# Row scaling of the normalised memory input moved from the Vector engine to the Scalar engine, with its own semaphore

A Trainium2 kernel in raw Bass, reviewed for correctness before it was run.

## The reference

~~~python
import math
import jax, jax.numpy as jnp
from jax import lax
import numpy as np
D_MODEL = 1024
BATCH = 1
SEQ = 512
DEPTH = 2
N_A_LAYERS = DEPTH // 2
N_B_LAYERS = DEPTH - N_A_LAYERS
CONV_WIDTH = 31
FOX_HEADS = 16
FOX_HEAD_DIM = D_MODEL // FOX_HEADS
MEM_LEN = 256
MEM_HEADS = 4
MEM_HEAD_DIM = D_MODEL // MEM_HEADS
D_FF = 4 * D_MODEL
Q_BLOCK = 128
RMS_EPS = 1e-6
LN_EPS = 1e-5
def rmsnorm(x, g):
    xf = x.astype(jnp.float32)
    y = xf * lax.rsqrt(jnp.mean(xf * xf, axis=-1, keepdims=True) + RMS_EPS)
    return (y * g.astype(jnp.float32)).astype(x.dtype)
def layernorm(x, g, b):
    xf = x.astype(jnp.float32)
    mu = jnp.mean(xf, axis=-1, keepdims=True)
    var = jnp.mean(jnp.square(xf - mu), axis=-1, keepdims=True)
    y = (xf - mu) * lax.rsqrt(var + LN_EPS)
    return (y * g.astype(jnp.float32) + b.astype(jnp.float32)).astype(x.dtype)
def conformer_conv(h, w_pw1, b_pw1, w_dw, b_dw, ln_g, ln_b, w_pw2, b_pw2):
    u = h @ w_pw1 + b_pw1
    a, gate = jnp.split(u, 2, axis=-1)
    u = a * jax.nn.sigmoid(gate)
    u = lax.conv_general_dilated(
        u, w_dw[:, None, :].astype(u.dtype),
        window_strides=(1,), padding=[(CONV_WIDTH - 1, 0)],
        dimension_numbers=("NWC", "WIO", "NWC"),
        feature_group_count=D_MODEL) + b_dw
    u = jax.nn.silu(layernorm(u, ln_g, ln_b))
    return u @ w_pw2 + b_pw2
def fox_attention(h, w_q, w_o, k, v, c_bhs):
    B, S, _ = h.shape
    nb = S // Q_BLOCK
    q = (h @ w_q).reshape(B, nb, Q_BLOCK, FOX_HEADS, FOX_HEAD_DIM).transpose(1, 0, 2, 3, 4)
    c_q = c_bhs.reshape(B, FOX_HEADS, nb, Q_BLOCK).transpose(2, 0, 1, 3)
    key_pos = jnp.arange(S)
    scale = 1.0 / math.sqrt(FOX_HEAD_DIM)
    def block(args):
        qi, ci, i = args
        s = jnp.einsum("bqhd,bkhd->bhqk", qi, k).astype(jnp.float32) * scale
        s = s + (ci[..., :, None] - c_bhs[:, :, None, :])
        q_pos = i * Q_BLOCK + jnp.arange(Q_BLOCK)
        mask = key_pos[None, :] <= q_pos[:, None]
        s = jnp.where(mask[None, None], s, -jnp.inf)
        p = jax.nn.softmax(s, axis=-1)
        return jnp.einsum("bhqk,bkhd->bqhd", p.astype(v.dtype), v)
    out = lax.map(block, (q, c_q, jnp.arange(nb)))
    out = out.transpose(1, 0, 2, 3, 4).reshape(B, S, D_MODEL)
    return out @ w_o
def memory_cross_attention(h, mem_n, w_q, w_k, w_v, w_o):
    B, S, _ = h.shape
    q = (h @ w_q).reshape(B, S, MEM_HEADS, MEM_HEAD_DIM)
    k = (mem_n @ w_k).reshape(B, MEM_LEN, MEM_HEADS, MEM_HEAD_DIM)
    v = (mem_n @ w_v).reshape(B, MEM_LEN, MEM_HEADS, MEM_HEAD_DIM)
    s = jnp.einsum("bshd,bmhd->bhsm", q, k).astype(jnp.float32) / math.sqrt(MEM_HEAD_DIM)
    p = jax.nn.softmax(s, axis=-1)
    o = jnp.einsum("bhsm,bmhd->bshd", p.astype(v.dtype), v).reshape(B, S, D_MODEL)
    return o @ w_o
def sqrelu_mlp(h, w1, w2):
    return jnp.square(jax.nn.relu(h @ w1)) @ w2
def first_inputs(seed: int = 0) -> dict:
    key = jax.random.key(seed)
    ks = iter(jax.random.split(key, 40))
    def nrm(shape, scale):
        return jax.random.normal(next(ks), shape, jnp.float32) * scale
    def gain(shape):
        return 1.0 + nrm(shape, 0.05)
    D = D_MODEL
    return {
        "x": nrm((BATCH, SEQ, D), 1.0),
        "mem": nrm((BATCH, MEM_LEN, D), 1.0),
        "norm_mix_g": gain((DEPTH, D)),
        "norm_mem_g": gain((DEPTH, D)),
        "norm_memsrc_g": gain((DEPTH, D)),
        "norm_ff_g": gain((DEPTH, D)),
        "mem_wq": nrm((DEPTH, D, D), D ** -0.5),
        "mem_wk": nrm((DEPTH, D, D), D ** -0.5),
        "mem_wv": nrm((DEPTH, D, D), D ** -0.5),
        "mem_wo": nrm((DEPTH, D, D), 0.5 * D ** -0.5),
        "ff_w1": nrm((DEPTH, D, D_FF), D ** -0.5),
        "ff_w2": nrm((DEPTH, D_FF, D), 0.5 * D_FF ** -0.5),
        "conv_pw1_w": nrm((N_A_LAYERS, D, 2 * D), D ** -0.5),
        "conv_pw1_b": nrm((N_A_LAYERS, 2 * D), 0.02),
        "conv_dw_w": nrm((N_A_LAYERS, CONV_WIDTH, D), CONV_WIDTH ** -0.5),
        "conv_dw_b": nrm((N_A_LAYERS, D), 0.02),
        "conv_ln_g": gain((N_A_LAYERS, D)),
        "conv_ln_b": nrm((N_A_LAYERS, D), 0.02),
        "conv_pw2_w": nrm((N_A_LAYERS, D, D), 0.5 * D ** -0.5),
        "conv_pw2_b": nrm((N_A_LAYERS, D), 0.02),
        "kv_norm_g": gain((D,)),
        "kvf_w": nrm((D, 2 * D + FOX_HEADS), D ** -0.5),
        "fgate_b": 3.0 + nrm((FOX_HEADS,), 0.5),
        "fox_wq": nrm((N_B_LAYERS, D, D), D ** -0.5),
        "fox_wo": nrm((N_B_LAYERS, D, D), 0.5 * D ** -0.5),
        "final_norm_g": gain((D,)),
    }
def first_block(x, mem, norm_mix_g, norm_mem_g, norm_memsrc_g, norm_ff_g,
              mem_wq, mem_wk, mem_wv, mem_wo, ff_w1, ff_w2,
              conv_pw1_w, conv_pw1_b, conv_dw_w, conv_dw_b, conv_ln_g, conv_ln_b,
              conv_pw2_w, conv_pw2_b,
              kv_norm_g, kvf_w, fgate_b, fox_wq, fox_wo, final_norm_g):
    B, S, D = x.shape
    k = v = c_bhs = None
    for l in range(DEPTH):
        if l == N_A_LAYERS:
            hk = rmsnorm(x, kv_norm_g)
            kvf = hk @ kvf_w
            k = kvf[..., :D].reshape(B, S, FOX_HEADS, FOX_HEAD_DIM)
            v = kvf[..., D:2 * D].reshape(B, S, FOX_HEADS, FOX_HEAD_DIM)
            log_f = jax.nn.log_sigmoid((kvf[..., 2 * D:] + fgate_b).astype(jnp.float32))
            c_bhs = jnp.cumsum(log_f, axis=1).transpose(0, 2, 1)
        h = rmsnorm(x, norm_mix_g[l])
        if l < N_A_LAYERS:
            a = l
            x = x + conformer_conv(h, conv_pw1_w[a], conv_pw1_b[a], conv_dw_w[a], conv_dw_b[a],
                                   conv_ln_g[a], conv_ln_b[a], conv_pw2_w[a], conv_pw2_b[a])
        else:
            bl = l - N_A_LAYERS
            x = x + fox_attention(h, fox_wq[bl], fox_wo[bl], k, v, c_bhs)
        h = rmsnorm(x, norm_mem_g[l])
        mem_n = rmsnorm(mem, norm_memsrc_g[l])
        x = x + memory_cross_attention(h, mem_n, mem_wq[l], mem_wk[l], mem_wv[l], mem_wo[l])
        h = rmsnorm(x, norm_ff_g[l])
        x = x + sqrelu_mlp(h, ff_w1[l], ff_w2[l])
    return rmsnorm(x, final_norm_g)
N_MIXERS = 2
N_HEADS = 16
HEAD_DIM = D_MODEL // N_HEADS
CONV_WIDTH_2 = 3
BRANCHES = ((128, 1), (512, 4), (2048, 16))
NUM_BUCKETS = 32
MAX_DISTANCE = 2048
D_FF_2 = ((8 * D_MODEL // 3 + 255) // 256) * 256
EPS = 1e-6
NEG_INF = -1e30
def rms_norm(x, g):
    xf = x.astype(jnp.float32)
    y = xf * lax.rsqrt(jnp.mean(xf * xf, axis=-1, keepdims=True) + EPS)
    return (y * g.astype(jnp.float32)).astype(x.dtype)
def t5_bucket(dist):
    exact = NUM_BUCKETS // 2
    df = jnp.maximum(dist, 1).astype(jnp.float32)
    large = exact + (jnp.log(df / exact) / math.log(MAX_DISTANCE / exact)
                     * (NUM_BUCKETS - exact)).astype(jnp.int32)
    large = jnp.minimum(large, NUM_BUCKETS - 1)
    return jnp.where(dist < exact, dist, large)
def short_conv_mixer(h, w_in, conv_k, w_out):
    b, c, u = jnp.split(h @ w_in, 3, axis=-1)
    y = lax.conv_general_dilated(
        c * u, conv_k[:, None, :].astype(u.dtype),
        window_strides=(1,), padding=[(CONV_WIDTH_2 - 1, 0)],
        dimension_numbers=("NWC", "WIO", "NWC"),
        feature_group_count=D_MODEL)
    return (b * y) @ w_out
def dilated_branch(q, k, v, rel_bias, window, dilation):
    bsz, seq, nh, dh = q.shape
    blk = window // dilation
    L = seq // dilation
    nb = -(-L // blk)
    Lp = nb * blk
    def sub(t):
        t = t.reshape(bsz, L, dilation, nh, dh).transpose(0, 2, 1, 3, 4)
        t = jnp.pad(t, ((0, 0), (0, 0), (0, Lp - L), (0, 0), (0, 0)))
        return t.reshape(bsz, dilation, nb, blk, nh, dh)
    def with_prev(t):
        prev = jnp.pad(t, ((0, 0), (0, 0), (1, 0), (0, 0), (0, 0), (0, 0)))[:, :, :-1]
        return jnp.concatenate([prev, t], axis=3)
    qb = sub(q)
    kk = with_prev(sub(k))
    vv = with_prev(sub(v))
    s = jnp.einsum("brnqhd,brnkhd->brnhqk", qb, kk,
                   preferred_element_type=jnp.float32) * (HEAD_DIM ** -0.5)
    qi = jnp.arange(blk)[:, None]
    ki = jnp.arange(2 * blk)[None, :]
    rel = qi + blk - ki
    band = (rel >= 0) & (rel <= blk)
    valid_start = (jnp.arange(nb)[:, None, None] > 0) | (ki >= blk)[None]
    mask = band[None] & valid_start
    bias = rel_bias[t5_bucket(jnp.clip(rel, 0) * dilation)]
    s = s + bias.transpose(2, 0, 1).astype(jnp.float32)
    s = jnp.where(mask[:, None], s, NEG_INF)
    lse = jax.nn.logsumexp(s, axis=-1)
    p = jnp.exp(s - lse[..., None])
    o = jnp.einsum("brnhqk,brnkhd->brnqhd", p.astype(v.dtype), vv,
                   preferred_element_type=jnp.float32)
    o = o.reshape(bsz, dilation, Lp, nh, dh)[:, :, :L]
    o = o.transpose(0, 2, 1, 3, 4).reshape(bsz, seq, nh, dh)
    lse = lse.transpose(0, 1, 2, 4, 3).reshape(bsz, dilation, Lp, nh)[:, :, :L]
    lse = lse.transpose(0, 2, 1, 3).reshape(bsz, seq, nh)
    return o, lse
def dilated_attention_mixer(h, w_qkv, w_out, rel_bias):
    bsz, seq, _ = h.shape
    qkv = (h @ w_qkv).reshape(bsz, seq, 3, N_HEADS, HEAD_DIM)
    q, k, v = qkv[:, :, 0], qkv[:, :, 1], qkv[:, :, 2]
    outs, lses = [], []
    for window, dilation in BRANCHES:
        o, l = dilated_branch(q, k, v, rel_bias, window, dilation)
        outs.append(o)
        lses.append(l)
    alpha = jax.nn.softmax(jnp.stack(lses, axis=0), axis=0)
    o = jnp.sum(alpha[..., None] * jnp.stack(outs, axis=0), axis=0)
    return o.reshape(bsz, seq, D_MODEL).astype(h.dtype) @ w_out
def swiglu(h, w_gate, w_up, w_down):
    return (jax.nn.silu(h @ w_gate) * (h @ w_up)) @ w_down
def second_inputs(seed: int = 0) -> dict:
    key = jax.random.key(seed)
    ks = jax.random.split(key, 14)
    n_conv = (DEPTH + 1) // 2
    n_attn = DEPTH // 2
    f32 = jnp.float32
    nrm = lambda k, shape, scale: jax.random.normal(k, shape, f32) * scale
    return {
        "x": nrm(ks[0], (BATCH, SEQ, D_MODEL), 1.0),
        "mix_norm": 1.0 + nrm(ks[1], (DEPTH, D_MODEL), 0.05),
        "ffn_norm": 1.0 + nrm(ks[2], (DEPTH, D_MODEL), 0.05),
        "final_norm": 1.0 + nrm(ks[3], (D_MODEL,), 0.05),
        "conv_w_in": nrm(ks[4], (n_conv, D_MODEL, 3 * D_MODEL), D_MODEL ** -0.5),
        "conv_kernel": nrm(ks[5], (n_conv, CONV_WIDTH_2, D_MODEL), CONV_WIDTH_2 ** -0.5),
        "conv_w_out": nrm(ks[6], (n_conv, D_MODEL, D_MODEL), D_MODEL ** -0.5),
        "attn_w_qkv": nrm(ks[7], (n_attn, D_MODEL, 3 * D_MODEL), D_MODEL ** -0.5),
        "attn_w_out": nrm(ks[8], (n_attn, D_MODEL, D_MODEL), D_MODEL ** -0.5),
        "rel_bias": nrm(ks[9], (NUM_BUCKETS, N_HEADS), 0.2),
        "ffn_w_gate": nrm(ks[10], (DEPTH, D_MODEL, D_FF_2), D_MODEL ** -0.5),
        "ffn_w_up": nrm(ks[11], (DEPTH, D_MODEL, D_FF_2), D_MODEL ** -0.5),
        "ffn_w_down": nrm(ks[12], (DEPTH, D_FF_2, D_MODEL), D_FF_2 ** -0.5),
    }
def second_block(x, mix_norm, ffn_norm, final_norm, conv_w_in, conv_kernel, conv_w_out,
              attn_w_qkv, attn_w_out, rel_bias, ffn_w_gate, ffn_w_up, ffn_w_down):
    for i in range(DEPTH):
        h = rms_norm(x, mix_norm[i])
        j = i // N_MIXERS
        if i % N_MIXERS == 0:
            x = x + short_conv_mixer(h, conv_w_in[j], conv_kernel[j], conv_w_out[j])
        else:
            x = x + dilated_attention_mixer(h, attn_w_qkv[j], attn_w_out[j], rel_bias)
        h = rms_norm(x, ffn_norm[i])
        x = x + swiglu(h, ffn_w_gate[i], ffn_w_up[i], ffn_w_down[i])
    return rms_norm(x, final_norm)
def setup_inputs(seed=0):
    out = dict(first_inputs(seed))
    for name, value in second_inputs(seed + 1).items():
        if name != "x":
            out[name + "_2"] = value
    return out
def reference(
    x, mem, norm_mix_g, norm_mem_g, norm_memsrc_g, norm_ff_g, mem_wq, mem_wk, mem_wv, mem_wo,
    ff_w1, ff_w2, conv_pw1_w, conv_pw1_b, conv_dw_w, conv_dw_b, conv_ln_g, conv_ln_b,
    conv_pw2_w, conv_pw2_b, kv_norm_g, kvf_w, fgate_b, fox_wq, fox_wo, final_norm_g, mix_norm_2,
    ffn_norm_2, final_norm_2, conv_w_in_2, conv_kernel_2, conv_w_out_2, attn_w_qkv_2,
    attn_w_out_2, rel_bias_2, ffn_w_gate_2, ffn_w_up_2, ffn_w_down_2,
):
    x = first_block(
        x, mem, norm_mix_g, norm_mem_g, norm_memsrc_g, norm_ff_g, mem_wq, mem_wk, mem_wv,
        mem_wo, ff_w1, ff_w2, conv_pw1_w, conv_pw1_b, conv_dw_w, conv_dw_b, conv_ln_g,
        conv_ln_b, conv_pw2_w, conv_pw2_b, kv_norm_g, kvf_w, fgate_b, fox_wq, fox_wo,
        final_norm_g,
    )
    return second_block(
        x, mix_norm_2, ffn_norm_2, final_norm_2, conv_w_in_2, conv_kernel_2, conv_w_out_2,
        attn_w_qkv_2, attn_w_out_2, rel_bias_2, ffn_w_gate_2, ffn_w_up_2, ffn_w_down_2,
    )
_drawn_inputs = setup_inputs
def setup_inputs(seed=0):
    import zlib
    import numpy as np
    out = dict(_drawn_inputs(seed))
    spreads = {}
    factors = {'norm_mem_g': 8.0,
     'norm_memsrc_g': 6.78,
     'conv_pw1_b': 4.607,
     'conv_ln_b': 5.295,
     'kv_norm_g': 3.771,
     'rel_bias_2': 3.053}
    for name, (base, spread) in spreads.items():
        noise = np.random.default_rng([zlib.crc32(name.encode()), seed]).standard_normal(out[name].shape)
        drawn = base * np.exp(spread * noise) if base else spread * noise
        out[name] = __import__('jax').numpy.asarray(drawn.astype(out[name].dtype))
    for name, factor in factors.items():
        out[name] = (out[name] * factor).astype(out[name].dtype)
    return out
~~~

## The kernel before

This version passed the check below.

Parts that the change does not touch are left out, as marked.

~~~python
from contextlib import ExitStack, contextmanager
import numpy as np
import concourse.bass as bass
from concourse import mybir
P = 128
F32 = mybir.dt.float32
F32R = mybir.dt.float32r
ALU = mybir.AluOpType
ACT = mybir.ActivationFunctionType
AX_X = mybir.AxisListType.X
D = 1024
S = 512
DC = D // P
TB = S // P
MEM = 256
MB = MEM // P
D_FF = 4 * D
D_FF2 = 2816
TAPS = 31
PAD = TAPS - 1
DVE_PAIRS = 3
CONV_PE = dict(psum_read=2)
ACC = 0
UNIT_A, UNIT_B, UNIT_C = 2, 4, 6
TURN_UNIT = (UNIT_C, UNIT_A)
MEAN, VARIANCE = ACC, ACC + 1
KV = dict(tiles=4, part_hi=2, part_lo=2)
ROUNDS = [(0, 5), (5, 5), (10, 5), (15, 5), (20, 4), (24, 4)]
PE_TAPS = 28
LATE_TAPS = dict(step=2 * (TAPS - PE_TAPS) + 1)
HEADS, HEAD_DIM = 16, 64
MEM_HEADS, MEM_HEAD_DIM = 4, 256
BUCKETS, MAX_DISTANCE = 32, 2048
BRANCHES = ((128, 1), (512, 4), (2048, 16))
RMS_EPS, LN_EPS = 1e-6, 1e-5
MASKED = -2.0 ** 100
EVEN, ODD = 0, 1
PAIRS = HEADS // 2
SCORED = (0, 2, 3, 1)
SHIFTED = ((EVEN, 0), (ODD, 3), (EVEN, 3), (ODD, 2), (ODD, 0), (EVEN, 2), (ODD, 1), (EVEN, 1))
EXPD = ((EVEN, 0), (ODD, 3), (ODD, 2), (ODD, 0), (EVEN, 3), (ODD, 1), (EVEN, 1), (EVEN, 2))
SUMMED = ((ODD, 2), (ODD, 0), (EVEN, 0), (EVEN, 2))
NORMED = ((ODD, 2), (ODD, 3), (ODD, 0), (ODD, 1), (EVEN, 1), (EVEN, 2), (EVEN, 3), (EVEN, 0))
TURNED = ((ODD, 1), (ODD, 0), (EVEN, 1), (EVEN, 0))
TURNED_KEYS = ((0,), (1, 3, 2))
TURNED_COLS = ((0, 512), (512, 1280))
WO_AHEAD = 2
LATE_PAIR = 4
SLOTS = 4
COLS = 512
GCOLS = 640
SBUF_BASE = 16640
GROUP = {
    "relu2": dict(psum_read=2, t_ready=2, part_hi=2, part_lo=2),
    "gate": dict(psum_read=2, gated=1, t_ready=1, part_hi=1, part_lo=1),
    "glu": dict(psum_read=2, gated=1, t_ready=1),
    "glu_split": dict(psum_read=2, gated=1, t_ready=1, part_hi=1, part_lo=1),
    "cu": dict(psum_read=2, step=4),
    "bmul": dict(psum_read=2, t_ready=2, part_hi=2, part_lo=2),
    "proj": dict(psum_read=2, part_hi=2, part_lo=2),
    "rows": dict(psum_read=2),
    "add": dict(psum_read=2),
}
CLOSING = dict(psum_read=4, bank_done=3, squared=4, step=3, part_hi=4)
LAST_TURNS = ((0, 0), (1, 0), None, (2, 0), (0, 1), (1, 1), (3, 0), (2, 1), (3, 1))
STATS = dict(pe_side=1, act_side=1, rstd_ready=1)
STATS_SPLIT = dict(pe_side=1, act_side=2, step=1, rstd_ready=1)
MEM_ROWS = dict(act_side=3, step=3)
MEM_TURN = dict(pe_side=2, part_hi=2, part_lo=2)
PARTIAL_SUMS = (1, 2, 2)
LN_CENTRED = dict(pe_side=1, step=7, squared=4)
LN_SUM = dict(pe_side=1, act_side=1)
LN_SCALED = dict(rstd_ready=1, step=4, gated=4, part_hi=4, part_lo=4)
GATES_SPLIT = dict(act_side=1, step=2)
GATES = dict(pe_side=1, psum_read=2)
GATES_SUM = dict(act_side=3, step=3)
COLUMNS = dict(pe_side=1, step=1)
TWO_NORMS = dict(pe_side=2, act_side=2, rstd_ready=5)
PROLOGUE = dict(pe_side=1, step=1)
TURN_X = dict(pe_side=1)
FIRST_LO = dict(taken=2, part_lo=1)
ROWS = dict(pe_side=2, step=3)
WARM, WARM_BETWEEN = 6, 2
def prep_counts(first, n, split=True, squares=True, last=False, twice=False):
    c = {}
    if split:
# ... lines 87 to 94 left out
VECTORS = {}
# ... lines 96 to 106 left out
def distance_tables():
# ... lines 108 to 121 left out
    return onehot, np.tile(logcount[None, :], (HEADS, 1))
# ... lines 123 to 176 left out
def schedule(b, e):
# ... lines 178 to 194 left out
    def add(src, rhs, gain=None, tiles=4, fresh=True, bias=None, row0=0, split=True,
            last=False, twice=None, after=None, since=0):
        for g in range(2):
# ... lines 198 to 208 left out
            if gain is not None:
                do("prep", prep_counts(2 * g, 2, split, last=last, twice=twice is not None), gain, 2 * g, 2, split,
                   last=last, twice=twice)
    def keys(layer, g, unit, **kw):
        do("kv", KV, f"mem_wk{layer}", g, "km", unit, **kw)
    def values(layer, g, unit, **kw):
        do("kv", KV, f"mem_wv{layer}", g, "vm", unit, **kw)
    def mem_attention(layer, next_gain):
        normed("proj", f"mem_wq{layer}", "h", "q", scale=MEM_HEAD_DIM ** -0.5)
        groups("proj", f"mem_wq{layer}", "h", "q", g=1, scale=MEM_HEAD_DIM ** -0.5, early="mem", layer=layer)
        do("attend", attention_counts("mem"), "mem")
        add(f"mem_wo{layer}", "q", gain=next_gain, fresh=False, after="mem")
    def ff(layer, next_gain, twice=None):
        up, down = f"ff_w1{layer}", f"ff_w2{layer}"
        rounds = D_FF // D
# ... lines 224 to 234 left out
        add(down, "mid", gain=next_gain, row0=(rounds - 1) * D, twice=twice)
    def swiglu(layer, next_gain, last=False):
        src, down = f"glu2{layer}", f"down2{layer}"
        normed("gate", src, "h", "mid", n=4)
# ... lines 239 to 243 left out
        add(down, "mid", gain=next_gain, tiles=rest, row0=2 * D, split=not last, last=last)
    def gain(name, layer=0):
        return VECTORS[name] + DC * layer
    def glu(g, gate, value, kind="glu", **kw):
# ... lines 248 to 255 left out
            done = PARTIAL_SUMS[p] if k + m == TAPS else 0
            do("conv", dict(step=2 * m + done), p, k, m)
    do("prologue", PROLOGUE)
    for half in range(2):
        pairs = (2 * half, 2 * half + 1)
        for p in pairs:
            do("turn_x", TURN_X, p)
            do("first_hi", dict(part_hi=1), gain("norm_mix_g"), p)
            do("first_lo", FIRST_LO, gain("norm_mix_g"), p)
        do("first_tiles", {}, 2 * half + 1, 1)
        for p in pairs:
            do("first_squares", dict(squared=1), p)
            do("first_sum", dict(step=2 if p else 1), p)
        do("first_tiles", {}, 2, 1 - half)
    summed = b.count["step"]
    do("rows", ROWS)
    rows_read = b.count["step"]
    normed("glu", "pw1", "h", first_group=True, summed=summed, units=(ACC, UNIT_A))
    mem_scaled = b.count["step"]
    taps(2)
    do("split_next", {}, 0, 1)
    do("mem_turn", MEM_TURN, 1, 0)
    do("split_next", {}, 1, 1)
    taps(7)
    do("mem_turn", MEM_TURN, 1, 1)
    taps(2)
    glu(1, UNIT_B, UNIT_C, free=((step, rows_read),), split_done=2, turn_layer=1,
        turn_free=((t_ready, 0), (part_lo, -2)), mem_scaled=mem_scaled)
    do("tables_out", {})
    taps(5)
    keys(1, 0, UNIT_A, free=((part_lo, 0),))
    taps(8)
    keys(1, 1, UNIT_B, free=((psum_read, -1),))
    taps(14)
    glu(2, UNIT_C, UNIT_A, free=((t_ready, 0), (part_lo, -2)))
    taps(5)
    do("diag_hi_first", {})
    values(1, 0, UNIT_B, free=((part_lo, 0),))
    do("diag_lo_first", {})
    taps(7)
    values(1, 1, UNIT_C, free=((psum_read, -1),))
    taps(2)
    do("split_next", {}, 0, 1)
    do("mem_turn", MEM_TURN, 0, 0)
    do("split_next", {}, 1, 1)
    do("keys_out", {}, -2)
    taps(7)
    do("mem_turn", MEM_TURN, 0, 1)
    taps(2)
    glu(3, UNIT_A, UNIT_B, "glu_split", free=((t_ready, 0), (part_lo, -6)), split_done=2, turn_layer=0,
        turn_free=((part_lo, -4), (part_lo, -2)), mem_scaled=mem_scaled)
    taps(3)
    keys(0, 0, UNIT_C, free=((part_lo, -1),), out_first=True)
    taps(7)
    keys(0, 1, UNIT_A, free=((psum_read, -1),))
    taps(DVE_PAIRS * TAPS)
    do("late_taps", LATE_TAPS)
    do("conv_pe", CONV_PE)
    do("ln_centred", LN_CENTRED)
    values(0, 0, UNIT_A, free=((part_lo, 0),))
    do("ln_sum", LN_SUM)
    do("ln_scaled", LN_SCALED)
    values(0, 1, UNIT_C, free=((part_lo, -8),), ahead=False)
    b.parity = 0
    add("pw2", "mid", gain=gain("norm_mem_g"), bias="conv_pw2_b", since=KV["part_lo"])
    do("skew", {})
    mem_attention(0, gain("norm_ff_g"))
    ff(0, gain("kv_norm_g"))
    do("gates_load", {})
# ... lines 325 to 358 left out
def build_in(nc, A, out, ctx):
    def sem(name):
        return ctx.enter_context(nc.semaphore(name))
    KB = 1024
# ... lines 363 to 370 left out
    R_X, R_H, R_MID = region(16 * KB), region(32 * KB), region(32 * KB)
    R_ST, R_W = region(16 * KB), region(32 * KB)
# ... lines 373 to 382 left out
    R_ACC = region(2 * KB)
    R_RSTD = region(2 * KB)
# ... lines 385 to 415 left out
    WID = 1280
# ... lines 417 to 430 left out
    ps = ctx.enter_context(nc.psum_tensor("ps", [P, 8, S], F32))
    negc_dram = nc.dram_tensor("negc_dram", (HEADS, S), F32, kind="Internal").ap()
    g_dram = nc.dram_tensor("g_dram", (HEADS, GCOLS), F32, kind="Internal").ap()
    skew_dram = nc.dram_tensor("skew_dram", (HEADS, P * GCOLS), F32, kind="Internal").ap()
    keys_dram = nc.dram_tensor("keys_dram", (P, 8 * D), F32, kind="Internal").ap()
    onehot, logcount = distance_tables()
    onehot_c = nc.inline_tensor(onehot, "onehot_c").ap()
    logcount_c = nc.inline_tensor(logcount, "logcount_c").ap()
    tile_loaded = [sem(f"tile_loaded{i}") for i in range(SLOTS)]
    tile_hi, tile_lo = sem("tile_hi"), sem("tile_lo")
    tiles_used = sem("tiles_used")
    bank_done = sem("bank_done")
    psum_read = sem("psum_read")
    t_ready = sem("t_ready")
    gated = sem("gated")
    part_hi, part_lo = sem("part_hi"), sem("part_lo")
    squared = sem("squared")
    step = sem("step")
    pe_side, act_side = sem("pe_side"), sem("act_side")
    rstd_ready = sem("rstd_ready")
    scaled = sem("scaled")
    consts = sem("consts")
    tap_parts, diag_hi, diag_lo = sem("tap_parts"), sem("diag_hi"), sem("diag_lo")
    diag_used = sem("diag_used")
    keys_out, keys_back = sem("keys_out"), sem("keys_back")
    rows_in, gain_in, mem_in = sem("rows_in"), sem("gain_in"), sem("mem_in")
    x_in = [sem(f"x_in{p}") for p in range(4)]
    taken = sem("taken")
    g_out, skewed, gates_in, negc_out, stored = (sem(n) for n in ("g_out", "skewed", "gates_in", "negc_out", "stored"))
    table_in = [sem(f"table_in{i}") for i in range(4)]
    scored, shifted, maxed, expd = (sem(n) for n in ("scored", "shifted", "maxed", "expd"))
    summed, turned = sem("summed"), sem("turned")
    normed_p, normed_last = sem("normed"), sem("normed_last")
    turned_hi, turned_lo, weighed = sem("turned_hi"), sem("turned_lo"), sem("weighed")
    copied_first, copied_rest = sem("copied_first"), sem("copied_rest")
    out_hi, out_lo = sem("out_hi"), sem("out_lo")
    def column(j):
        return vec[:, j:j + 1]
    def squares_at(p):
# ... lines 470 to 478 left out
    TILES = dry.count["tiles"]
# ... lines 480 to 511 left out
    ROWS_IN = 16 * (len(row_loads) - 1)
    FIRST_ROWS = rows[0][2]
    block = ctx.enter_context(nc.Block())
    @block.sync
    def _(sp):
# ... lines 517 to 536 left out
        for layer in range(2):
# ... lines 538 to 540 left out
            src_of[f"down2{layer}"] = plain(A["ffn_w_down_2"][layer])
        def group(kind, src, g, rhs, dst, fresh, tiles, row0=0, first_group=False, after=None, **_):
            nonlocal stage_at
            for j in range(tiles):
# ... lines 545 to 561 left out
        def output():
            for i in range(TB - 1):
                sp.wait_ge(t_ready, b.at("t_ready", i + 1))
                sp.wait_ge(gated, b.at("gated", i + 1))
                sp.dma_start(out[0, i * P:(i + 1) * P, :], xnat[:, i, :]).then_inc(stored, 16)
# ... lines 567 to 576 left out
    def _(pool):
# ... lines 578 to 611 left out
        def attend(kind):
            offs, widths, _keys, _pt = attention_shape(kind)
            if kind == "mem":
                for h in range(MEM_HEADS):
                    for i in range(TB - 1):
                        pool.wait_ge(summed, b.at("summed", TB * h + i + 1))
                        row, n = prob_m[h % 2][:, offs[i]:offs[i] + widths[i]], 4 * (h % 2) + i
                        pool.tensor_scalar(row, row, small[:, 24 + n:25 + n], None, ALU.mult).then_inc(normed_p, 1)
                    if MEM_HEADS - 3 <= h < MEM_HEADS - 1:
                        tile(h - (MEM_HEADS - 3))
# ... lines 622 to 631 left out
            for j in range(WO_AHEAD, 4):
                tile(j)
        def kv(src, g, dst, unit, **_):
            group("kv", src, g, "hm", dst, False, KV["tiles"])
        schedule(b, dict(group=group, kv=kv, diag_lo_first=diag_lo_first, conv_pe=conv_pe, attend=attend))
    @block.tensor
    def _(pe):
        b = Book(pe)
        unit_sems = {"step": step, "psum_read": psum_read, "t_ready": t_ready, "part_lo": part_lo}
        def wait_free(free):
            for name, at in free:
                pe.wait_ge(unit_sems[name], at if at > 0 else b.at(name, at))
        attention = None
        def sums(bank, of=acc):
            pe.matmul(ps[:, bank, :], ones[:, :], of[:, :], start=True, stop=True).then_inc(pe_side, 1)
        def group(kind, src, g, rhs, dst, fresh, tiles, stats=False, rows=None, width=S, settled=False,
                  columns=False, since=0, two_norms=False, early=None,
                  layer=0, after=None, first_group=False, summed=None, units=None, free=None,
                  turn_free=None, turn_layer=0, mem_scaled=0, closing=False, **_):
            r_hi, r_lo = operand[rhs]
            base, banks = 4 * b.parity, banks_of(b, units)
            nonlocal attention
            if free is None:
                pe.wait_ge(psum_read, b.at("psum_read", -2))
            else:
                wait_free(free)
            for j in range(tiles):
                if turn_free and j in (1, 3):
                    wait_free(turn_free[j // 2:j // 2 + 1])
                    turn_memory(turn_layer, j // 2, mem_scaled)
                if first_group and j == 1:
                    turn_pair(2)
                    turn_pair(3)
                if first_group and j == 3:
                    turn_rows()
                if early and j == 2:
                    pe.wait_ge(psum_read, b.at("psum_read"))
                    pe.wait_ge(part_lo, b.at("part_lo"))
                    if layer:
                        pe.wait_ge(keys_back, 64)
                    if early == "fox":
                        pe.wait_ge(consts, 3)
                    if early == "mem":
                        attention = attention_steps(4 - base)
                        attention[0](0)
                    else:
                        attention = pair_steps(early, 4 - base)
                        for i in SCORED[0:3]:
# ... lines 680 to 753 left out
            if stats:
                pe.wait_ge(act_side, b.at("act_side", 1 if first_group else 2))
            if two_norms:
                pe.wait_ge(act_side, b.at("act_side", 1))
# ... lines 758 to 792 left out
            pe.wait_ge(gain_in, 16)
            pe.transpose(ps[:, 2, 0:FIRST_ROWS], vrow[0:FIRST_ROWS, 0, :], ident[0:FIRST_ROWS, 0:FIRST_ROWS]).then_inc(pe_side, 1)
        def turn_x(p):
            if p < 2:
                turn_pair(p)
                warm(WARM_BETWEEN)
        def turn_rows():
            pe.wait_ge(part_lo, 4)
            pe.wait_ge(taken, 8)
            pe.wait_ge(rows_in, ROWS_IN)
            for r in range(4):
                n = min(P, n_rows - r * P)
                last = pe.transpose(ps[:, 7, r * P:r * P + n], vrow[0:n, r, :], ident[0:n, 0:n])
            last.then_inc(pe_side, 1)
            for c, n in ((0, S), (S, GCOLS - S)):
                last = pe.matmul(ps[0:HEADS, 5 + c // S, 0:n], relb[:, :], onehot_sb[:, c:c + n],
                                 start=True, stop=True)
            last.then_inc(pe_side, 1)
        def turn_memory(layer, half, mem_scaled):
            pe.wait_ge(step, mem_scaled)
            for c in range(4 * half, 4 * half + 4):
                for i in range(MB):
                    o = (c % 2) * MEM + i * P
                    last = pe.transpose(ps[:, TURN_UNIT[layer] + c // 2 % 2, o:o + P], memn[:, i, c * P:(c + 1) * P], ident[:, :])
                if c % 2:
                    last.then_inc(pe_side, 1)
        def kv(src, g, dst, unit, free=(), **_):
            wait_free(free)
            for j in range(KV["tiles"]):
                slot, _v = loaded_at(b, j)
                pe.wait_ge(tile_lo, b.at("tiles", j + 1))
                for a in range(2):
                    k = 2 * j + a
                    for n in range(4 if dst == "km" else MB):
                        packed = dst == "km" and n % 2
                        c = slice(n * P, (n + 1) * P)
                        if dst == "km":
                            to = ps[:, unit + n // 2, n % 2 * MEM:n % 2 * MEM + MEM]
# ... lines 831 to 996 left out
        def output():
            halves = (4 * b.parity, 4 - 4 * b.parity)
            sums_bank = halves[0] + TB - 1
            def turn(i, half):
                for a in range(4):
                    last = pe.transpose(ps[:, halves[half] + i, a * P:(a + 1) * P],
# ... lines 1003 to 1029 left out
    def _(act):
        b = Book(act)
        def split_tiles(first, n):
            for m in range(first, first + n):
# ... lines 1034 to 1037 left out
                act.wait_ge(tiles_used, b.at("tiles", m - SLOTS + 1))
                act.activation(w_hi[:, slot], stage[:, slot], ACT.Copy).then_inc(tile_hi, 1)
        def root(bank, eps, to=rstd):
            act.activation(to[:, :], ps[:, bank, :], ACT.Sqrt, scale=1.0 / D, bias=eps_col(eps)).then_inc(act_side, 1)
# ... lines 1042 to 1045 left out
        def group(kind, src, g, rhs, dst, fresh, tiles, at=0, stats=False, rows=None, width=S, ahead=True,
# ... lines 1047 to 1054 left out
            if stats and not first_group:
                act.wait_ge(step, b.at("step"))
                act.activation(sum_hi[:, :], acc[:, :], ACT.Copy).then_inc(act_side, 1)
            if early in ("fox", "dil"):
                load_tables, exps, _turned, _out = pair_steps(early, 4 - 4 * b.parity)
# ... lines 1060 to 1076 left out
            if stats:
                act.wait_ge(pe_side, b.at("pe_side", 1))
                root(4 - 4 * b.parity, RMS_EPS)
            if first_group:
                split_tiles(SLOTS, 1)
                mem_rows(STATS["act_side"])
                split_tiles(SLOTS + 1, tiles - 2)
            if two_norms:
                act.wait_ge(pe_side, b.at("pe_side", 2))
                root(4 - 4 * b.parity, RMS_EPS, acc)
                act.wait_ge(rstd_ready, b.at("rstd_ready", 3))
                act.activation(rstd[:, :], rstd[:, :], ACT.Sqrt, scale=1.0 / D, bias=eps_col(RMS_EPS)).then_inc(act_side, 1)
            if kind in ("glu", "glu_split"):
                act.wait_ge(psum_read, b.at("psum_read", 1))
                for a in range(2):
                    last = act.activation(t[:, a, :], t[:, a, :], ACT.Sigmoid,
                                          bias=column(VECTORS["conv_pw1_b"] + DC + 2 * at + a))
                last.then_inc(gated, 1)
            if kind == "glu_split":
                act.wait_ge(t_ready, b.at("t_ready", 1))
                act.activation(u_hi[:, :, PAD:PAD + S], t[:, 0:2, :], ACT.Copy).then_inc(part_hi, 1)
            if kind == "gate":
                act.wait_ge(psum_read, b.at("psum_read", 1))
                act.activation(t[:, 0:2, :], t[:, 0:2, :], ACT.Silu).then_inc(gated, 1)
                act.wait_ge(t_ready, b.at("t_ready", 1))
                act.activation(mid_hi[:, 2 * at:2 * at + 2, :], t[:, 2:4, :], ACT.Copy).then_inc(part_hi, 1)
            if kind in ("relu2", "bmul"):
                for a in range(2):
                    act.wait_ge(t_ready, b.at("t_ready", a + 1))
                    act.activation(mid_hi[:, 4 * at + 2 * a:4 * at + 2 * a + 2, :], t[:, 2 * a:2 * a + 2, :],
                                   ACT.Copy).then_inc(part_hi, 1)
            if early == "mem":
                exps, norm_last, _turned, _out = attention_steps(4 - 4 * b.parity)
                for i in range(TB):
                    exps(0, i)
                norm_last(0)
            if early in ("fox", "dil"):
                for eo, i in EXPD:
                    exps(0, eo, i)
            if kind == "proj":
                for a, (to, frm) in enumerate(proj_parts(dst, 0, at, width)):
                    act.wait_ge(psum_read, b.at("psum_read", a + 1))
                    act.activation(to, frm, ACT.Copy).then_inc(part_hi, 1)
            if early == "mem":
                split_tiles(SLOTS + WO_AHEAD, tiles - WO_AHEAD)
            elif ahead and not early:
                split_tiles(SLOTS + tiles - 1, 1)
        def kv(src, g, dst, unit, ahead=True, out_first=False, **_):
# ... lines 1125 to 1129 left out
            for a, to in enumerate(kv_parts_of(dst, g, 0)):
                act.activation(to, ps[:, unit + a, :], ACT.Copy).then_inc(part_hi, 1)
            if ahead:
                split_tiles(SLOTS + KV["tiles"] - 1, 1)
# ... lines 1134 to 1146 left out
        def rows():
            act.dma_start(memn[:, :, :], A["mem"][0].rearrange("(i p) d -> p i d", p=P)).then_inc(mem_in, 16)
        def mem_rows(before):
            act.wait_ge(mem_in, 16)
            for i in range(MB):
                act.activation(junk[:, :], memn[:, i, :], ACT.Square, accum_out=small[:, i:i + 1]).then_inc(act_side, 1)
                act.wait_ge(act_side, b.at("act_side", before + i + 1))
            act.activation(small[:, 2:4], small[:, 0:2], ACT.Sqrt, scale=1.0 / D, bias=eps_col(RMS_EPS)).then_inc(act_side, 1)
            act.wait_ge(step, b.at("step"))
            act.dma_start(g_dram, g_tab[:, :]).then_inc(g_out, 16)
        def mem_turn(layer, half):
            for m in range(2):
                act.wait_ge(pe_side, b.at("pe_side", m + 1))
# ... lines 1160 to 1173 left out
        def diag_hi_first():
            taps = vec[:, VECTORS["conv_dw_w"]:VECTORS["conv_dw_w"] + TAPS * DC].rearrange("p (k c) -> p c k", c=DC)
            act.activation(tap_hi[:, :, :], taps[:, 2 * DVE_PAIRS:, :], ACT.Copy).then_inc(tap_parts, 1)
            diagonal_rounds(0, 2)
        def conv_pe():
# ... lines 1179 to 1227 left out
        def prep_twice(gain, inner, first, n):
            for m in range(n):
# ... lines 1230 to 1236 left out
                for c in (2 * p, 2 * p + 1):
                    last = act.activation(x[:, c, :], x[:, c, :], ACT.Copy, scale=column(inner + c))
                last.then_inc(scaled, 1)
                act.wait_ge(scaled, b.at("scaled", m + 1))
                for c in (2 * p, 2 * p + 1):
                    last = act.activation(h_hi[:, c, :], x[:, c, :], ACT.Copy, scale=column(gain + c))
# ... lines 1243 to 1263 left out
        def ln_scaled():
            split_tiles(SLOTS, 1)
            for p in range(4):
# ... lines 1267 to 1271 left out
                act.wait_ge(gated, b.at("gated", p + 1))
                act.activation(mid_hi[:, 2 * p:2 * p + 2, :], conv[:, 2 * p:2 * p + 2, :], ACT.Copy).then_inc(part_hi, 1)
                if p < 3:
                    split_tiles(SLOTS + p + 1, 1)
        def gates_split():
            act.wait_ge(gates_in, 32)
            act.wait_ge(step, b.at("step", 1))
            act.activation(wf_hi[:, :, 0:HEADS], wf[:, :, :], ACT.Copy).then_inc(act_side, 1)
        def gates_sum():
            act.wait_ge(step, b.at("step", 1))
# ... lines 1282 to 1290 left out
        def gates_load():
            act.wait_ge(psum_read, b.at("psum_read"))
            act.dma_start(wf[:, :, :], A["kvf_w"][:, 2 * D:2 * D + HEADS].rearrange("(k p) n -> p k n", p=P)).then_inc(gates_in, 16)
            act.dma_start(small[0:HEADS, 50:51], A["fgate_b"].rearrange("(h a) -> h a", a=1)).then_inc(gates_in, 16)
        def attention_steps(sb):
            ob = 4 - sb
            offs, widths, _keys, _pt = attention_shape("mem")
            def exps(h, i):
# ... lines 1299 to 1303 left out
                act.activation(row, ps[:, sb + i, 0:widths[i]], ACT.Exp, bias=small[:, 8 + n:9 + n],
                               accum_out=small[:, 16 + n:17 + n]).then_inc(expd, 1)
            def norm_last(h):
                i, n = TB - 1, 4 * (h % 2) + TB - 1
                row = prob_m[h % 2][:, offs[i]:offs[i] + widths[i]]
                act.wait_ge(summed, b.at("summed", TB * (h + 1)))
                act.activation(row, row, ACT.Copy, scale=small[:, 24 + n:25 + n]).then_inc(normed_last, 1)
            def turned_parts(h):
                act.wait_ge(turned, b.at("turned", h + 1))
                if h >= 2:
                    act.wait_ge(weighed, b.at("weighed", h - 1))
                act.activation(pt_hi_m[h % 2][:, :], flat(ps[:, ob:ob + 3, :], MB * S), ACT.Copy).then_inc(turned_hi, 1)
            def out_parts(h):
                act.wait_ge(weighed, b.at("weighed", h + 1))
                to, frm = out_of("mem", h, q_hi, ob)
                act.activation(to, frm, ACT.Copy).then_inc(out_hi, 1)
            return exps, norm_last, turned_parts, out_parts
        def pair_steps(kind, sb):
# ... lines 1322 to 1396 left out
        def output():
# ... lines 1398 to 1402 left out
            for i in range(TB):
                act.wait_ge(pe_side, b.at("pe_side", LAST_TURNS.index((i, 1)) + 1))
                act.activation(xnat[:, i, S:2 * S], ps[:, halves[1] + i, :], ACT.Copy, scale=small[:, 4 + i:5 + i]).then_inc(gated, 1)
        schedule(b, dict(prologue=prologue, first_hi=first_hi, first_squares=first_squares, rows=rows, group=group, kv=kv, split_next=split_next, mem_turn=mem_turn, prep=prep,
                         first_tiles=split_tiles, prep_all=prep_all, tables_out=tables_out, skew=skew, diag_hi_first=diag_hi_first, ln_sum=ln_sum, keys_out=keys_out_dma, keys_back=keys_back_dma, conv_pe=conv_pe,
# ... lines 1408 to 1411 left out
    def _(dve):
# ... lines 1413 to 1422 left out
        def settle():
            dve.wait_ge(psum_read, b.at("psum_read"))
            dve.wait_ge(t_ready, b.at("t_ready"))
            dve.wait_ge(part_lo, b.at("part_lo"))
            dve.wait_ge(step, b.at("step"))
        def group(kind, src, g, rhs, dst, fresh, tiles, at=0, stats=False, rows=None, width=S, scale=None,
# ... lines 1429 to 1457 left out
            if stats:
                dve.wait_ge(act_side, b.at("act_side", 1 if first_group else 2))
                dve.reciprocal(rstd[:, :], rstd[:, :]).then_inc(rstd_ready, 1)
            if two_norms:
# ... lines 1462 to 1503 left out
            if kind in ("glu", "glu_split"):
                dve.wait_ge(psum_read, b.at("psum_read", 2))
                dve.wait_ge(gated, b.at("gated", 1))
                for a in range(2):
                    c = 2 * at + a
                    to = u_pad[:, c, PAD:PAD + S] if kind == "glu" else t[:, a, :]
                    last = dve.scalar_tensor_tensor(out=to, in0=ps[:, banks[2 + a], :], in1=t[:, a, :],
                                                    scalar=column(VECTORS["conv_pw1_b"] + c), op0=ALU.add, op1=ALU.mult)
                last.then_inc(t_ready, 1)
            if kind == "glu_split":
                dve.wait_ge(part_hi, b.at("part_hi", 1))
                lo_of(u_lo[:, :, PAD:PAD + S], t[:, 0:2, :], u_hi[:, :, PAD:PAD + S]).then_inc(part_lo, 1)
            if kind == "gate":
                dve.wait_ge(psum_read, b.at("psum_read", 2))
                dve.wait_ge(gated, b.at("gated", 1))
                dve.tensor_tensor(t[:, 2:4, :], t[:, 0:2, :], t[:, 2:4, :], ALU.mult).then_inc(t_ready, 1)
                dve.wait_ge(part_hi, b.at("part_hi", 1))
                cs = slice(2 * at, 2 * at + 2)
                lo_of(mid_lo[:, cs, :], t[:, 2:4, :], mid_hi[:, cs, :]).then_inc(part_lo, 1)
            if kind in ("relu2", "bmul"):
                for a in range(2):
# ... lines 1525 to 1529 left out
                    else:
                        last = dve.tensor_tensor(here, here, y2[:, cs, :], ALU.mult)
                    last.then_inc(t_ready, 1)
                for a in range(2):
                    here, cs = t[:, 2 * a:2 * a + 2, :], slice(4 * at + 2 * a, 4 * at + 2 * a + 2)
# ... lines 1535 to 1597 left out
            dve.wait_ge(part_hi, p + 1)
            lo_of_h(gain, p, True).then_inc(part_lo, 1)
            dve.tensor_copy(x[:, 2 * p, :], ps[:, 4 + 2 * (p % 2), :]).then_inc(taken, 1)
        def first_sum(p):
            dve.wait_ge(squared, p + 1)
            take(p, 2 * (p % 2), 0)
        def rows_out():
            dve.wait_ge(pe_side, b.at("pe_side", 1))
            dve.tensor_copy(vec[:, FIRST_ROWS:], ps[:, 7, FIRST_ROWS:n_rows]).then_inc(step, 1)
            dve.wait_ge(pe_side, b.at("pe_side", 2))
            dve.wait_ge(rows_in, ROWS_IN)
            dve.tensor_tensor(g_tab[:, :], flat(ps[0:HEADS, 5:7, :], GCOLS), g_log[:, :], ALU.add).then_inc(step, 1)
            dve.memset(u_hi[:, :, 0:PAD].bitcast(F32), 0.0)
            dve.memset(u_lo[:, :, 0:PAD].bitcast(F32), 0.0)
            dve.memset(u_pad[:, :, 0:PAD], 0.0).then_inc(step, 1)
        def mem_rows(before):
            dve.wait_ge(act_side, b.at("act_side", before + 3))
            dve.reciprocal(small[:, 2:4], small[:, 2:4]).then_inc(step, 1)
            dve.wait_ge(step, b.at("step", 1))
            for i in range(MB):
                dve.tensor_scalar(memn[:, i, :], memn[:, i, :], small[:, 2 + i:3 + i], None, ALU.mult).then_inc(step, 1)
        def mem_turn(layer, half):
            for m in range(2):
                dve.wait_ge(part_hi, b.at("part_hi", m + 1))
                for a in range(2):
                    c = 4 * half + 2 * m + a
                    last = dve.scalar_tensor_tensor(
                        out=hm_lo[:, c, :], in0=ps[:, TURN_UNIT[layer] + m, a * MEM:(a + 1) * MEM],
                        scalar=column(VECTORS["norm_memsrc_g"] + DC * layer + c), in1=hm_hi[:, c, :].bitcast(F32),
                        op0=ALU.mult, op1=ALU.subtract)
                last.then_inc(part_lo, 1)
        def kv(src, g, dst, unit, **_):
            for a, (to, hi) in enumerate(zip(kv_parts_of(dst, g, 1), kv_parts_of(dst, g, 0))):
                dve.wait_ge(part_hi, b.at("part_hi", a + 1))
                lo_of(to, ps[:, unit + a, :], hi).then_inc(part_lo, 1)
        def take(p, a, done, to=acc):
            if p == 0:
                dve.tensor_tensor(to[:, :], t[:, a, :], t[:, a + 1, :], ALU.add).then_inc(step, 1)
                return done + 1
# ... lines 1637 to 1666 left out
        def conv_taps(pair, first, n):
            cs = (2 * pair, 2 * pair + 1)
            w = VECTORS["conv_dw_w"]
            if first == 0:
                dve.wait_ge(t_ready, b.at("t_ready"))
                dve.wait_ge(psum_read, b.at("psum_read"))
                for a, c in enumerate(cs):
# ... lines 1674 to 1701 left out
        def late_taps():
            dve.wait_ge(t_ready, b.at("t_ready"))
            dve.wait_ge(part_lo, b.at("part_lo"))
            last_d = TAPS - PE_TAPS - 1
# ... lines 1706 to 1770 left out
        def gates_sum():
            dve.wait_ge(psum_read, b.at("psum_read"))
            dve.wait_ge(gates_in, 32)
            dve.tensor_scalar(f_t[:, 0, :], f_t[:, 0, :], small[0:HEADS, 50:51], None, ALU.add).then_inc(step, 1)
            dve.wait_ge(step, b.at("step", 1))
            dve.tensor_scalar(f_t[:, 2, :], f_t[:, 0, :], -1.0, 0.0, ALU.mult, ALU.max).then_inc(step, 1)
# ... lines 1777 to 1785 left out
        def attention_steps(sb):
            ob = 4 - sb
            _offs, widths, _keys, _pt = attention_shape("mem")
            def peak(h, i):
                n = 4 * (h % 2) + i
                dve.wait_ge(scored, b.at("scored", TB * h + i + 1))
                dve.reduce_max(small[:, 8 + n:9 + n], ps[:, sb + i, 0:widths[i]], AX_X, negate=True).then_inc(maxed, 1)
            def over_sum(h, i):
                n = 4 * (h % 2) + i
                dve.wait_ge(expd, b.at("expd", TB * h + i + 1))
                dve.reciprocal(small[:, 24 + n:25 + n], small[:, 16 + n:17 + n]).then_inc(summed, 1)
            def turned_parts(h):
                dve.wait_ge(turned_hi, b.at("turned_hi", h + 1))
                lo_of(pt_lo_m[h % 2][:, :], flat(ps[:, ob:ob + 3, :], MB * S), pt_hi_m[h % 2][:, :]).then_inc(turned_lo, 1)
            def out_parts(h):
                dve.wait_ge(out_hi, b.at("out_hi", h + 1))
# ... lines 1802 to 1804 left out
        def pair_steps(kind, sb):
# ... lines 1806 to 1808 left out
            def shift(p, eo, i):
# ... lines 1810 to 1812 left out
                if (eo, i) == SHIFTED[0] and p >= 2:
                    dve.wait_ge(turned, b.at("turned", 4 * (p - 1)))
                dve.wait_ge(table_in[k], 16 * (b.count.get("tables", 0) + p // 2 + 1))
                last = 2 if i == 0 else i
                dve.wait_ge(scored, b.at("scored", 8 * p + 2 * SCORED.index(last) + eo + 1))
# ... lines 1818 to 1896 left out
INPUTS = ["x", "mem", "norm_mix_g", "norm_mem_g", "norm_memsrc_g", "norm_ff_g", "mem_wq", "mem_wk", "mem_wv",
# ... lines 1898 to 1902 left out
def kernel(**inputs):
# ... lines 1904 to 1907 left out
    for name in INPUTS:
        a = np.ascontiguousarray(inputs[name])
        arrays[f"in_{name}"] = a
        aps[name] = nc.dram_tensor(f"in_{name}", a.shape, mybir.dt.from_np(a.dtype), kind="ExternalInput").ap()
    out = nc.dram_tensor("out", (1, S, D), F32, kind="ExternalOutput").ap()
# ... lines 1913 to 1916 left out
~~~

## The change

The RMS-normalised memory rows in `memn` used to be scaled by the Vector engine, inside the first GLU group, ahead of the convolution taps that load that engine. The change gives the two multiplications to the Scalar engine as in-place `ACT.Copy` activations with a per-partition `scale`, placed after the first group's sigmoids. A new semaphore `rows_scaled` tells the Tensor engine when both row blocks are ready. The `mem_scaled` argument goes away, and the first group now counts one `step` in place of three for the memory rows.

~~~diff
--- before.py
+++ after.py
@@ -64,9 +64,9 @@
 CLOSING = dict(psum_read=4, bank_done=3, squared=4, step=3, part_hi=4)
 LAST_TURNS = ((0, 0), (1, 0), None, (2, 0), (0, 1), (1, 1), (3, 0), (2, 1), (3, 1))
 STATS = dict(pe_side=1, act_side=1, rstd_ready=1)
 STATS_SPLIT = dict(pe_side=1, act_side=2, step=1, rstd_ready=1)
-MEM_ROWS = dict(act_side=3, step=3)
+MEM_ROWS = dict(act_side=3, step=1, rows_scaled=2)
 MEM_TURN = dict(pe_side=2, part_hi=2, part_lo=2)
 PARTIAL_SUMS = (1, 2, 2)
 LN_CENTRED = dict(pe_side=1, step=7, squared=4)
 LN_SUM = dict(pe_side=1, act_side=1)
@@ -270,18 +270,17 @@
     summed = b.count["step"]
     do("rows", ROWS)
     rows_read = b.count["step"]
     normed("glu", "pw1", "h", first_group=True, summed=summed, units=(ACC, UNIT_A))
-    mem_scaled = b.count["step"]
     taps(2)
     do("split_next", {}, 0, 1)
     do("mem_turn", MEM_TURN, 1, 0)
     do("split_next", {}, 1, 1)
     taps(7)
     do("mem_turn", MEM_TURN, 1, 1)
     taps(2)
     glu(1, UNIT_B, UNIT_C, free=((step, rows_read),), split_done=2, turn_layer=1,
-        turn_free=((t_ready, 0), (part_lo, -2)), mem_scaled=mem_scaled)
+        turn_free=((t_ready, 0), (part_lo, -2)))
     do("tables_out", {})
     taps(5)
     keys(1, 0, UNIT_A, free=((part_lo, 0),))
     taps(8)
@@ -302,9 +301,9 @@
     taps(7)
     do("mem_turn", MEM_TURN, 0, 1)
     taps(2)
     glu(3, UNIT_A, UNIT_B, "glu_split", free=((t_ready, 0), (part_lo, -6)), split_done=2, turn_layer=0,
-        turn_free=((part_lo, -4), (part_lo, -2)), mem_scaled=mem_scaled)
+        turn_free=((part_lo, -4), (part_lo, -2)))
     taps(3)
     keys(0, 0, UNIT_C, free=((part_lo, -1),), out_first=True)
     taps(7)
     keys(0, 1, UNIT_A, free=((psum_read, -1),))
@@ -447,9 +446,9 @@
     squared = sem("squared")
     step = sem("step")
     pe_side, act_side = sem("pe_side"), sem("act_side")
     rstd_ready = sem("rstd_ready")
-    scaled = sem("scaled")
+    scaled, rows_scaled = sem("scaled"), sem("rows_scaled")
     consts = sem("consts")
     tap_parts, diag_hi, diag_lo = sem("tap_parts"), sem("diag_hi"), sem("diag_lo")
     diag_used = sem("diag_used")
     keys_out, keys_back = sem("keys_out"), sem("keys_back")
@@ -646,9 +645,9 @@
             pe.matmul(ps[:, bank, :], ones[:, :], of[:, :], start=True, stop=True).then_inc(pe_side, 1)
         def group(kind, src, g, rhs, dst, fresh, tiles, stats=False, rows=None, width=S, settled=False,
                   columns=False, since=0, two_norms=False, early=None,
                   layer=0, after=None, first_group=False, summed=None, units=None, free=None,
-                  turn_free=None, turn_layer=0, mem_scaled=0, closing=False, **_):
+                  turn_free=None, turn_layer=0, closing=False, **_):
             r_hi, r_lo = operand[rhs]
             base, banks = 4 * b.parity, banks_of(b, units)
             nonlocal attention
             if free is None:
@@ -657,9 +656,9 @@
                 wait_free(free)
             for j in range(tiles):
                 if turn_free and j in (1, 3):
                     wait_free(turn_free[j // 2:j // 2 + 1])
-                    turn_memory(turn_layer, j // 2, mem_scaled)
+                    turn_memory(turn_layer, j // 2)
                 if first_group and j == 1:
                     turn_pair(2)
                     turn_pair(3)
                 if first_group and j == 3:
@@ -807,10 +806,10 @@
             for c, n in ((0, S), (S, GCOLS - S)):
                 last = pe.matmul(ps[0:HEADS, 5 + c // S, 0:n], relb[:, :], onehot_sb[:, c:c + n],
                                  start=True, stop=True)
             last.then_inc(pe_side, 1)
-        def turn_memory(layer, half, mem_scaled):
-            pe.wait_ge(step, mem_scaled)
+        def turn_memory(layer, half):
+            pe.wait_ge(rows_scaled, MB)
             for c in range(4 * half, 4 * half + 4):
                 for i in range(MB):
                     o = (c % 2) * MEM + i * P
                     last = pe.transpose(ps[:, TURN_UNIT[layer] + c // 2 % 2, o:o + P], memn[:, i, c * P:(c + 1) * P], ident[:, :])
@@ -1091,8 +1090,12 @@
                 for a in range(2):
                     last = act.activation(t[:, a, :], t[:, a, :], ACT.Sigmoid,
                                           bias=column(VECTORS["conv_pw1_b"] + DC + 2 * at + a))
                 last.then_inc(gated, 1)
+            if first_group:
+                act.wait_ge(step, b.at("step", 1))
+                for i in range(MB):
+                    act.activation(memn[:, i, :], memn[:, i, :], ACT.Copy, scale=small[:, 2 + i:3 + i]).then_inc(rows_scaled, 1)
             if kind == "glu_split":
                 act.wait_ge(t_ready, b.at("t_ready", 1))
                 act.activation(u_hi[:, :, PAD:PAD + S], t[:, 0:2, :], ACT.Copy).then_inc(part_hi, 1)
             if kind == "gate":
@@ -1612,11 +1615,8 @@
             dve.memset(u_pad[:, :, 0:PAD], 0.0).then_inc(step, 1)
         def mem_rows(before):
             dve.wait_ge(act_side, b.at("act_side", before + 3))
             dve.reciprocal(small[:, 2:4], small[:, 2:4]).then_inc(step, 1)
-            dve.wait_ge(step, b.at("step", 1))
-            for i in range(MB):
-                dve.tensor_scalar(memn[:, i, :], memn[:, i, :], small[:, 2 + i:3 + i], None, ALU.mult).then_inc(step, 1)
         def mem_turn(layer, half):
             for m in range(2):
                 dve.wait_ge(part_hi, b.at("part_hi", m + 1))
                 for a in range(2):
~~~

## The check

The check is the build for the chip, then a run in the instruction-level simulator with its race detector on. The run must end, and the outputs must be finite and agree with the reference within bounds. The ways it can end:

A. it passes
B. a data race: two accesses to the same memory (SBUF, PSUM or DRAM) that nothing orders, a PSUM bank conflict among them
C. a semaphore race: a wait that different increments can meet, or an increment or clear that is not ordered with a wait and can change what the wait sees
D. deadlock or hang: instructions wait on each other for ever, whether the build finds the cycle, the simulator stops, or the run times out
E. NaN or inf turns up in an output or on the way
F. wrong values: finite, but they differ from the reference by more than the check allows
G. a read of memory that was never written or still holds another tile's data, or an access out of bounds
H. the build refuses the kernel: no space, an operand or instruction that the hardware rules do not allow, or a check of the builder such as low-precision accumulation
I. the chip stops the program with an error

## The review, before the run

**Order on `memn`, the buffer that changes writer.**
- The DMA fills it and ACT waits `act.wait_ge(mem_in, 16)`.
- ACT reads each block in a `Square` and waits `b.at("act_side", before + i + 1)` after each one. Both reads have completed before ACT's later in-place write.
- The only visible reader after the write is `turn_memory`, which now waits `pe.wait_ge(rows_scaled, MB)`.
- ACT increments `rows_scaled` once per block, in one place, under `first_group`, so the final value is 2 = `MB`. Neither block alone can satisfy the wait.
- The layer-0 turn in the fourth GLU group meets the same wait, which is already true by then.
- Any later reuse of this memory is ordered behind the PE reads, and so behind the ACT writes.

**Order on `small[:, 2:4]`.**
- ACT's `Sqrt` writes it as the third memory increment of `act_side`.
- DVE waits `before + 3`, with `before` = `STATS["act_side"]` = 1, takes the reciprocal and increments `step`.
- ACT waits `b.at("step", 1)` before using the columns as `scale`. The removed DVE code used the same expression with the same base.
- The first group uses `STATS`, which has no `step`, so the reciprocal is the only `step` increment in the group. It lands on `rows_read + 1`.
- The visible later uses of `small` are columns 4 and up, long afterwards.

**Counts.**
- `MEM_ROWS` now has `step=1`, and DVE's `mem_rows` makes exactly one increment.
- `act_side=3` still matches two squares and one root.
- Later `step` waits are relative to the book and move down by two on every engine together.
- `rows_read` is an absolute value taken before the group, so it does not move.
- The PE wait on `rows_scaled` is absolute and needs no book entry.
- Every visible use of `mem_scaled` is gone: schedule, PE `group` and `turn_memory`.

**Deadlock.**
- ACT's new wait needs DVE's reciprocal, which needs ACT's `Sqrt`, earlier in ACT's own program.
- DVE may run `mem_rows` before or after its GLU arithmetic. In either case the `gated` and `act_side` increments it needs come from ACT instructions ahead of the new wait.
- PE's `turn_memory` runs in the second GLU group, while ACT scales in the first, before it reaches `mem_turn`.
- The last `split_tiles` of the first group is delayed, but nothing ACT waits for in between depends on it.

**PSUM after the `step` wait is dropped.**
- `turn_memory` for layer 1 writes banks 2 and 3, which were the first GLU's `UNIT_A`.
- `(t_ready, 0)` covers DVE's last read of those banks. `(part_lo, -2)` covers the first half-turn before the second overwrites it. That DVE work itself follows ACT's `part_hi`.
- Layer 0 has `(part_lo, -4)` and `(part_lo, -2)`. None of these needed the old `step` wait.

**Operands and numerics.**
- `ACT.Copy` with a `[P, 1]` scale is already used for the probabilities and for `h_hi`.
- The Trainium skill's page "ScalarE: Activation LUTs" states that ACTIVATE computes in fp32 and takes a per-partition pointer scale. It also says that copy is present in every table set.
- The multiplication is the same fp32 product as before.
- Input and output are the same access pattern in SBUF, so the in-place write has no shifted overlap.
- One further semaphore stays within the 256 on the core, of which some are reserved.

**Least trust.** The unprinted DVE `group` lines that call `mem_rows`, and the unprinted merge of `MEM_ROWS` into the group's counts. A leftover wait for `b.at("step", 3)` there would hang. The old in-function wait on `step` and its matching relative base argue that the call sits in the same group, and no visible line needs the old count.

Chances: A 90%, B 2%, C 2%, D 3%, E 0.5%, F 1%, G 0.5%, H 0.5%, I 0.5%.

Forecast: A

## The result

The version passed the check. It also gave the right result on a Trainium2 chip.

## Which parts matter

Each of these was run through the same check:

- the change without its part at lines 1095 to 1618 (from `if kind == "glu_split":`) of the kernel before: failed with a data race ("RaceCondition: Single-core race (core 0) / READ(ps) without proper synchronization with prior op WRITE(ps) which is DVE instruction #40, but this READ is only synchronized with DVE instructions through #39. / Prior Instruction I-18175 : DVE TensorScalarPtr wait:S[psum_read]>=2 out=[dt.float32@ps_set:[[4096, 128], [1, 512]]] in=[dt.float32@u_pad_86_set:[[3252, 128], [1, 512]], dt.float32@vec_69_set+192:[[440, 128], [1, 1]], dt.float32@vec_69_set+136:[[440, 128], [1, 1]]] op0=AluOpType.mult reverse0=False op1=AluOpType.add reverse1=False apply_transpose=Fa")

## Why

**Result.** The version passes the check. One run with a part left out points to the count that has to change together with the moved instructions.

**The `step` count.** `step` is shared by many DVE instructions, and each engine's book turns relative waits into absolute values.
- After the change, DVE's `mem_rows` increments `step` once, at the reciprocal, and `MEM_ROWS` says `step=1`.
- Before it, the reciprocal and two `tensor_scalar` instructions made three, and the book said 3.

The run that left out the last part, the new ACT lines and the removal of the DVE lines, kept the rest of the change. DVE then made three increments against a book that counted one, so the semaphore ran two ahead of every later relative wait.

The check stopped with a data race: a READ of `ps` "only synchronized with DVE instructions through #39", while DVE instruction #40 wrote it. That instruction multiplies `u_pad` by one column of `vec` and adds another. This fits the opening of the depthwise convolution, since `conv_taps` waits on `psum_read` when `first == 0`. A wait on `step` met by the surplus would explain the report. The printed text names neither the reading instruction nor its wait, so this link is inferred.

That run also kept PE's wait on `rows_scaled` with nothing to increment it. The race was reported first, and no hang was shown.

The opposite slip, `step=3` with one increment, would put the book two ahead. Waits could then be met late, or never (not run).

**`memn` into the transposes.** ACT writes each block in place and then does `.then_inc(rows_scaled, 1)`. PE waits `pe.wait_ge(rows_scaled, MB)` before it reads either block. `MB` is 2 and nothing else increments this semaphore, so neither block alone meets the wait. The layer-0 turn meets the same value later. If PE had kept its wait on `step`, that wait would have ordered it with DVE's reciprocal, not with ACT's writes (not run).

**`small[:, 2:4]` into the scaling.** ACT's `Sqrt` writes it. DVE waits `b.at("act_side", before + 3)`, takes the reciprocal and increments `step`. ACT waits `act.wait_ge(step, b.at("step", 1))` before it uses the columns as `scale`. `STATS` and `GROUP["glu"]` contain no `step`, so the first increment counted in this group is the reciprocal. Without that wait nothing in the new lines would order the scale operand with DVE (not run).

**The squares before the overwrite.** ACT reads `memn` in `Square` and waits for its own `act_side` after each block, so the in-place `Copy` comes after completed reads.

**PSUM.** The dropped `step` wait in `turn_memory` ordered PE with the scaled rows. `turn_free` still guards the banks: for layer 1 `(t_ready, 0)` covers DVE's read of `UNIT_A`, and `(part_lo, -2)` covers the first half before the second.

**Not settled.** No run isolates the `rows_scaled` wait, the new ACT wait or the retained bank waits. Nothing shown says whether the kernel became faster.

## On a chip

This version gave the right result on a Trainium2 chip. In general, the skill's "VectorE: DVE Perf Modes" reports that a statistic used as the scale of the same engine's next operation can be read stale on silicon without a semaphore. Here the code puts `step` between the reciprocal and the ACT scaling; speed is not shown.

## The review in hindsight

The forecast of A was right. The deciding step was the count: the review matched `step=1` to "exactly one increment" in DVE's `mem_rows` and noted that later relative waits "move down by two on every engine together". The run with the last part left out breaks that match, and also leaves `rows_scaled` without an increment; it fails with a data race, which fits the weight the review put on the count.

It also closed the new hand-off properly by finding the only incrementer of `rows_scaled` and checking that neither block alone satisfies `MB`.

One emphasis was narrower than the evidence. Under least trust the review considered a leftover wait that is too high and would hang. It did not work out the opposite direction, surplus increments that let a later wait pass early. That is the inferred cause of the run's failure, which turned up at a read of `ps` and not at `memn`. The conclusion was not affected.

## What to carry to other kernels

When instructions that increment a shared counting semaphore move to another engine, change the book's count and the increments together, and compare them number by number. Surplus increments can let later waits pass early, so the race can be reported at a buffer the change never touched. A dedicated semaphore for the moved result is easy to check: list every incrementer and see that the wait needs all of them.
